# Stick-breaking attention: score bank kept in PSUM between the two score stages, and the head schedule around it

A Trainium2 kernel in raw Bass, reviewed for correctness before it was run.

## The reference

~~~python
import jax, jax.numpy as jnp
from jax import lax
import numpy as np
import jax
import jax.numpy as jnp
D_MODEL = 2048
BATCH = 1
SEQ = 256
DEPTH = 1
N_META = 16
SB_HEADS = 8
SB_HEAD_DIM = D_MODEL // 16
SB_WIDTH = SB_HEADS * SB_HEAD_DIM
POOL_WINDOWS = (2, 4, 8, 16)
POOL_GROUPS = len(POOL_WINDOWS)
POOL_WIDTH = D_MODEL // 2
POOL_GROUP_DIM = POOL_WIDTH // POOL_GROUPS
Q_BLOCK = 128
RMS_EPS = 1e-6
IN_SIZES = (SB_WIDTH, SB_WIDTH, SB_WIDTH, SB_WIDTH, POOL_WIDTH, POOL_WIDTH, D_MODEL, D_MODEL)
IN_COLS = sum(IN_SIZES)
def rmsnorm(x, gain):
    xf = x.astype(jnp.float32)
    y = xf * lax.rsqrt(jnp.mean(xf * xf, axis=-1, keepdims=True) + RMS_EPS)
    return (y * gain.astype(jnp.float32)).astype(x.dtype)
def stick_breaking_block(q_blk, k_pre, v_pre, q0):
    nq = q_blk.shape[1]
    nk = k_pre.shape[1]
    z = jnp.einsum('bqhd,bkhd->bhqk', q_blk.astype(jnp.float32), k_pre.astype(jnp.float32)) * (SB_HEAD_DIM ** -0.5)
    qpos = q0 + jnp.arange(nq)
    kpos = jnp.arange(nk)
    causal = kpos[None, :] < qpos[:, None]
    log_1m_beta = jnp.where(causal, jax.nn.log_sigmoid(-z), 0.0)
    between = lax.cumsum(log_1m_beta, axis=3, reverse=True) - log_1m_beta
    a = jnp.where(causal, jnp.exp(jax.nn.log_sigmoid(z) + between), 0.0)
    o = jnp.einsum('bhqk,bkhd->bqhd', a, v_pre.astype(jnp.float32))
    return o
def stick_breaking_attention(q, k, v):
    L = q.shape[1]
    bounds = [(0, N_META)] + [(s, min(s + Q_BLOCK, L)) for s in range(N_META, L, Q_BLOCK)]
    outs = [stick_breaking_block(q[:, s:e], k[:, :e], v[:, :e], s) for (s, e) in bounds]
    return jnp.concatenate(outs, axis=1)
def multiscale_pool(u):
    L = u.shape[1]
    wmax = max(POOL_WINDOWS)
    c = jnp.cumsum(jnp.pad(u, ((0, 0), (wmax, 0), (0, 0))), axis=1)
    steps = jnp.arange(1, L + 1, dtype=jnp.float32)[None, :, None]
    outs = []
    for g, w in enumerate(POOL_WINDOWS):
        sl = slice(g * POOL_GROUP_DIM, (g + 1) * POOL_GROUP_DIM)
        win_sum = c[:, wmax:, sl] - c[:, wmax - w:wmax - w + L, sl]
        cnt = jnp.minimum(steps, float(w))
        outs.append(win_sum / cnt - u[:, :, sl])
    return jnp.stack(outs, axis=2)
def hybrid_layer(x, gain, w_in, pool_w, pool_scale, w_attn_up, w_pool_up, w_out):
    B, L, _ = x.shape
    h = rmsnorm(x, gain)
    zin = h @ w_in.astype(h.dtype)
    cuts = np.cumsum(IN_SIZES)[:-1].tolist()
    q, k, v, g_attn, u, g_pool, m_attn, m_pool = jnp.split(zin, cuts, axis=-1)
    q = q.reshape(B, L, SB_HEADS, SB_HEAD_DIM)
    k = k.reshape(B, L, SB_HEADS, SB_HEAD_DIM)
    v = v.reshape(B, L, SB_HEADS, SB_HEAD_DIM)
    o_attn = stick_breaking_attention(q, k, v).reshape(B, L, SB_WIDTH)
    o_attn = (o_attn * jax.nn.silu(g_attn.astype(jnp.float32))).astype(x.dtype)
    y_attn = o_attn @ w_attn_up.astype(x.dtype)
    pooled = multiscale_pool(u.astype(jnp.float32))
    mixed = jnp.einsum('blgc,gcd->blgd', pooled, pool_w.astype(jnp.float32)).reshape(B, L, POOL_WIDTH)
    o_pool = (mixed * pool_scale.astype(jnp.float32) * jax.nn.silu(g_pool.astype(jnp.float32))).astype(x.dtype)
    y_pool = o_pool @ w_pool_up.astype(x.dtype)
    merged = jax.nn.sigmoid(m_attn) * y_attn + jax.nn.sigmoid(m_pool) * y_pool
    return x + merged @ w_out.astype(x.dtype)
def first_inputs(seed: int = 0) -> dict:
    key = jax.random.key(seed)
    ks = jax.random.split(key, 10)
    f32 = jnp.float32
    x = jax.random.normal(ks[0], (BATCH, SEQ, D_MODEL), f32)
    meta_tokens = jax.random.normal(ks[1], (N_META, D_MODEL), f32)
    norm_gain = 1.0 + 0.02 * jax.random.normal(ks[2], (DEPTH, D_MODEL), f32)
    w_in = jax.random.normal(ks[3], (DEPTH, D_MODEL, IN_COLS), f32) * D_MODEL ** -0.5
    pool_w = jax.random.normal(ks[4], (DEPTH, POOL_GROUPS, POOL_GROUP_DIM, POOL_GROUP_DIM), f32) * POOL_GROUP_DIM ** -0.5
    pool_scale = 1.0 + 0.1 * jax.random.normal(ks[5], (DEPTH, POOL_WIDTH), f32)
    w_attn_up = jax.random.normal(ks[6], (DEPTH, SB_WIDTH, D_MODEL), f32) * SB_WIDTH ** -0.5
    w_pool_up = jax.random.normal(ks[7], (DEPTH, POOL_WIDTH, D_MODEL), f32) * POOL_WIDTH ** -0.5
    w_out = jax.random.normal(ks[8], (DEPTH, D_MODEL, D_MODEL), f32) * D_MODEL ** -0.5
    final_gain = 1.0 + 0.02 * jax.random.normal(ks[9], (D_MODEL,), f32)
    return {"x": x, "meta_tokens": meta_tokens, "norm_gain": norm_gain, "w_in": w_in,
            "pool_w": pool_w, "pool_scale": pool_scale, "w_attn_up": w_attn_up,
            "w_pool_up": w_pool_up, "w_out": w_out, "final_gain": final_gain}
def first_block(x, meta_tokens, norm_gain, w_in, pool_w, pool_scale, w_attn_up, w_pool_up, w_out, final_gain):
    B = x.shape[0]
    meta = jnp.broadcast_to(meta_tokens.astype(x.dtype)[None], (B, N_META, x.shape[2]))
    hs = jnp.concatenate([meta, x], axis=1)
    for layer in range(DEPTH):
        hs = hybrid_layer(hs, norm_gain[layer], w_in[layer], pool_w[layer], pool_scale[layer],
                          w_attn_up[layer], w_pool_up[layer], w_out[layer])
    return rmsnorm(hs, final_gain)[:, N_META:]
CHUNK = 64
RET_HEADS = 8
RET_DK = D_MODEL // 16
RET_DV = D_MODEL // RET_HEADS
GDN_HEADS = 16
GDN_DK = D_MODEL // GDN_HEADS
GDN_DV = D_MODEL // GDN_HEADS
CONV_K = 4
XATTN_HEADS = 4
XATTN_DH = D_MODEL // XATTN_HEADS
MEM_TOKENS = 256
D_FF = 4 * D_MODEL
ROPE_THETA = 10000.0
NORM_EPS = 1e-6
GDN_QKV = 2 * GDN_HEADS * GDN_DK + GDN_HEADS * GDN_DV
IN_SPLITS = (RET_HEADS * RET_DK, RET_HEADS * RET_DK, RET_HEADS * RET_DV, RET_HEADS * RET_DV,
             GDN_QKV, GDN_HEADS, GDN_HEADS, GDN_HEADS * GDN_DV, D_MODEL, D_MODEL)
IN_WIDTH = sum(IN_SPLITS)
def rms_norm(x, g):
    xf = x.astype(jnp.float32)
    y = xf * lax.rsqrt(jnp.mean(xf * xf, axis=-1, keepdims=True) + NORM_EPS)
    return (y * g.astype(jnp.float32)).astype(x.dtype)
def l2_normalize(t):
    return t * lax.rsqrt(jnp.sum(t * t, axis=-1, keepdims=True) + 1e-6)
def rope(t, positions):
    d = t.shape[-1]
    inv_freq = 1.0 / (ROPE_THETA ** (jnp.arange(0, d, 2, dtype=jnp.float32) / d))
    ang = positions.astype(jnp.float32)[..., None] * inv_freq
    cos = jnp.cos(ang)[:, :, None, :]
    sin = jnp.sin(ang)[:, :, None, :]
    t1, t2 = t[..., : d // 2], t[..., d // 2:]
    return jnp.concatenate([t1 * cos - t2 * sin, t1 * sin + t2 * cos], axis=-1)
def to_chunks(t):
    b, s, h, d = t.shape
    return t.reshape(b, s // CHUNK, CHUNK, h, d).transpose(1, 0, 3, 2, 4)
def from_chunks(t):
    n, b, h, c, d = t.shape
    return t.transpose(1, 0, 3, 2, 4).reshape(b, n * c, h, d)
def causal_conv(t, w):
    c = t.shape[-1]
    return lax.conv_general_dilated(
        t, w.astype(t.dtype)[:, None, :], window_strides=(1,),
        padding=[(CONV_K - 1, 0)], dimension_numbers=("NWC", "WIO", "NWC"),
        feature_group_count=c)
def retention_chunked(q, k, v):
    b, _, h, dk = q.shape
    dv = v.shape[-1]
    idx = jnp.arange(CHUNK, dtype=jnp.float32)
    log_gamma = jnp.log1p(-jnp.exp2(-5.0 - jnp.arange(RET_HEADS, dtype=jnp.float32)))
    intra_decay = jnp.exp(log_gamma[:, None, None] * jnp.abs(idx[:, None] - idx[None, :]))
    q_decay = jnp.exp(log_gamma[:, None] * (idx + 1.0))[:, :, None]
    k_decay = jnp.exp(log_gamma[:, None] * (CHUNK - 1.0 - idx))[:, :, None]
    chunk_decay = jnp.exp(log_gamma * CHUNK)[:, None, None]
    def step(state, xs):
        q_i, k_i, v_i = xs
        scores = jnp.einsum("bhid,bhjd->bhij", q_i, k_i) * intra_decay
        o = (jnp.einsum("bhij,bhje->bhie", scores, v_i)
             + jnp.einsum("bhid,bhde->bhie", q_i * q_decay, state))
        state = state * chunk_decay + jnp.einsum("bhjd,bhje->bhde", k_i * k_decay, v_i)
        return state, o
    s0 = jnp.zeros((b, h, dk, dv), jnp.float32)
    _, o = lax.scan(step, s0, (to_chunks(q), to_chunks(k), to_chunks(v)))
    return from_chunks(o)
def gated_delta_chunked(q, k, v, g, beta):
    b, _, h, dk = q.shape
    dv = v.shape[-1]
    qc, kc, vc = to_chunks(q), to_chunks(k), to_chunks(v)
    gc = to_chunks(g[..., None])[..., 0]
    bc = to_chunks(beta[..., None])
    cum_g = jnp.cumsum(gc, axis=-1)
    causal = jnp.tril(jnp.ones((CHUNK, CHUNK), dtype=bool))
    strict = jnp.tril(jnp.ones((CHUNK, CHUNK), dtype=bool), -1)
    decay = jnp.exp(jnp.where(causal, cum_g[..., :, None] - cum_g[..., None, :], -jnp.inf))
    kb = kc * bc
    eye = jnp.eye(CHUNK, dtype=jnp.float32)
    m = jnp.where(strict, jnp.einsum("nbhid,nbhjd->nbhij", kb, kc) * decay, 0.0)
    t = lax.linalg.triangular_solve(eye + m, jnp.broadcast_to(eye, m.shape),
                                    left_side=True, lower=True, unit_diagonal=True)
    u = t @ (vc * bc)
    w = t @ (kb * jnp.exp(cum_g)[..., None])
    qk = jnp.einsum("nbhid,nbhjd->nbhij", qc, kc) * decay
    def step(state, xs):
        q_i, k_i, u_i, w_i, g_i, qk_i = xs
        v_new = u_i - w_i @ state
        o = (q_i * jnp.exp(g_i)[..., None]) @ state + qk_i @ v_new
        g_last = g_i[..., -1:]
        state = (state * jnp.exp(g_last)[..., None]
                 + jnp.einsum("bhcd,bhce->bhde", k_i * jnp.exp(g_last - g_i)[..., None], v_new))
        return state, o
    s0 = jnp.zeros((b, h, dk, dv), jnp.float32)
    _, o = lax.scan(step, s0, (qc, kc, u, w, cum_g, qk))
    return from_chunks(o)
def hybrid_mixer(h, positions, w_in, conv_w, a_log, dt_bias, ret_gn_g, gdn_norm_g, w_out):
    f32 = jnp.float32
    b, s, _ = h.shape
    proj = h @ w_in
    (rq, rk, rv, rg, gqkv, ga, gb, gz, gate_a, gate_b) = jnp.split(
        proj, np.cumsum(IN_SPLITS)[:-1].tolist(), axis=-1)
    rq = rope(rq.astype(f32).reshape(b, s, RET_HEADS, RET_DK), positions)
    rk = rope(rk.astype(f32).reshape(b, s, RET_HEADS, RET_DK), positions) * (RET_DK ** -0.5)
    rv = rv.astype(f32).reshape(b, s, RET_HEADS, RET_DV)
    yr = retention_chunked(rq, rk, rv)
    mu = jnp.mean(yr, axis=-1, keepdims=True)
    var = jnp.mean(jnp.square(yr - mu), axis=-1, keepdims=True)
    yr = (yr - mu) * lax.rsqrt(var + 1e-5) * ret_gn_g.astype(f32).reshape(RET_HEADS, RET_DV)
    yr = jax.nn.silu(rg.astype(f32)) * yr.reshape(b, s, RET_HEADS * RET_DV)
    gqkv = jax.nn.silu(causal_conv(gqkv, conv_w)).astype(f32)
    gq, gk, gv = jnp.split(gqkv, [GDN_HEADS * GDN_DK, 2 * GDN_HEADS * GDN_DK], axis=-1)
    gq = l2_normalize(gq.reshape(b, s, GDN_HEADS, GDN_DK)) * (GDN_DK ** -0.5)
    gk = l2_normalize(gk.reshape(b, s, GDN_HEADS, GDN_DK))
    gv = gv.reshape(b, s, GDN_HEADS, GDN_DV)
    beta = jax.nn.sigmoid(gb.astype(f32))
    log_a = -jnp.exp(a_log.astype(f32)) * jax.nn.softplus(ga.astype(f32) + dt_bias.astype(f32))
    yg = gated_delta_chunked(gq, gk, gv, log_a, beta)
    yg = yg * lax.rsqrt(jnp.mean(yg * yg, axis=-1, keepdims=True) + NORM_EPS) * gdn_norm_g.astype(f32)
    yg = jax.nn.silu(gz.astype(f32)) * yg.reshape(b, s, GDN_HEADS * GDN_DV)
    merged = jax.nn.sigmoid(gate_a.astype(f32)) * yr + jax.nn.sigmoid(gate_b.astype(f32)) * yg
    return merged.astype(h.dtype) @ w_out
def cross_attention(h, mem_n, w_q, w_kv, w_o):
    f32 = jnp.float32
    b, s, _ = h.shape
    q = (h @ w_q).reshape(b, s, XATTN_HEADS, XATTN_DH).astype(f32)
    k, v = jnp.split(mem_n @ w_kv, 2, axis=-1)
    k = k.reshape(b, -1, XATTN_HEADS, XATTN_DH).astype(f32)
    v = v.reshape(b, -1, XATTN_HEADS, XATTN_DH).astype(f32)
    scores = jnp.einsum("bshd,bmhd->bhsm", q, k) * (XATTN_DH ** -0.5)
    p = jax.nn.softmax(scores, axis=-1)
    o = jnp.einsum("bhsm,bmhd->bshd", p, v).reshape(b, s, D_MODEL).astype(h.dtype)
    return o @ w_o
def second_inputs(seed: int = 0) -> dict:
    key = jax.random.key(seed)
    ks = jax.random.split(key, 24)
    f32 = jnp.float32
    def dense(k, shape, fan_in):
        return jax.random.normal(k, shape, f32) * (fan_in ** -0.5)
    def gain(k, shape):
        return 1.0 + 0.02 * jax.random.normal(k, shape, f32)
    dt = jnp.exp(jax.random.uniform(ks[5], (DEPTH, GDN_HEADS), f32)
                 * (jnp.log(0.1) - jnp.log(0.001)) + jnp.log(0.001))
    return {
        "x": jax.random.normal(ks[0], (BATCH, SEQ, D_MODEL), f32),
        "mem": jax.random.normal(ks[1], (BATCH, MEM_TOKENS, D_MODEL), f32),
        "positions": jnp.broadcast_to(jnp.arange(SEQ, dtype=jnp.int32), (BATCH, SEQ)),
        "norm_mix_g": gain(ks[2], (DEPTH, D_MODEL)),
        "w_in": dense(ks[3], (DEPTH, D_MODEL, IN_WIDTH), D_MODEL),
        "conv_w": dense(ks[4], (DEPTH, CONV_K, GDN_QKV), CONV_K),
        "gdn_a_log": jnp.log(jax.random.uniform(ks[6], (DEPTH, GDN_HEADS), f32, 1.0, 16.0)),
        "gdn_dt_bias": dt + jnp.log(-jnp.expm1(-dt)),
        "ret_gn_g": gain(ks[7], (DEPTH, RET_HEADS * RET_DV)),
        "gdn_norm_g": gain(ks[8], (DEPTH, GDN_DV)),
        "w_out": dense(ks[9], (DEPTH, D_MODEL, D_MODEL), D_MODEL),
        "norm_x_g": gain(ks[10], (DEPTH, D_MODEL)),
        "norm_mem_g": gain(ks[11], (DEPTH, D_MODEL)),
        "w_xq": dense(ks[12], (DEPTH, D_MODEL, D_MODEL), D_MODEL),
        "w_xkv": dense(ks[13], (DEPTH, D_MODEL, 2 * D_MODEL), D_MODEL),
        "w_xo": dense(ks[14], (DEPTH, D_MODEL, D_MODEL), D_MODEL),
        "norm_ffn_g": gain(ks[15], (DEPTH, D_MODEL)),
        "w_ff1": dense(ks[16], (DEPTH, D_MODEL, D_FF), D_MODEL),
        "w_ff2": dense(ks[17], (DEPTH, D_FF, D_MODEL), D_FF),
        "norm_final_g": gain(ks[18], (D_MODEL,)),
    }
def second_block(x, mem, positions, norm_mix_g, w_in, conv_w, gdn_a_log, gdn_dt_bias,
              ret_gn_g, gdn_norm_g, w_out, norm_x_g, norm_mem_g, w_xq, w_xkv, w_xo,
              norm_ffn_g, w_ff1, w_ff2, norm_final_g):
    for l in range(DEPTH):
        h = rms_norm(x, norm_mix_g[l])
        x = x + hybrid_mixer(h, positions, w_in[l], conv_w[l], gdn_a_log[l], gdn_dt_bias[l],
                             ret_gn_g[l], gdn_norm_g[l], w_out[l])
        h = rms_norm(x, norm_x_g[l])
        mem_n = rms_norm(mem, norm_mem_g[l])
        x = x + cross_attention(h, mem_n, w_xq[l], w_xkv[l], w_xo[l])
        h = rms_norm(x, norm_ffn_g[l])
        x = x + jnp.square(jax.nn.relu(h @ w_ff1[l])) @ w_ff2[l]
    return rms_norm(x, norm_final_g)
def setup_inputs(seed=0):
    out = dict(first_inputs(seed))
    for name, value in second_inputs(seed + 1).items():
        if name != "x":
            out[name + "_2"] = value
    return out
def reference(
    x, meta_tokens, norm_gain, w_in, pool_w, pool_scale, w_attn_up, w_pool_up, w_out,
    final_gain, mem_2, positions_2, norm_mix_g_2, w_in_2, conv_w_2, gdn_a_log_2, gdn_dt_bias_2,
    ret_gn_g_2, gdn_norm_g_2, w_out_2, norm_x_g_2, norm_mem_g_2, w_xq_2, w_xkv_2, w_xo_2,
    norm_ffn_g_2, w_ff1_2, w_ff2_2, norm_final_g_2,
):
    x = first_block(
        x, meta_tokens, norm_gain, w_in, pool_w, pool_scale, w_attn_up, w_pool_up, w_out,
        final_gain,
    )
    return second_block(
        x, mem_2, positions_2, norm_mix_g_2, w_in_2, conv_w_2, gdn_a_log_2, gdn_dt_bias_2,
        ret_gn_g_2, gdn_norm_g_2, w_out_2, norm_x_g_2, norm_mem_g_2, w_xq_2, w_xkv_2, w_xo_2,
        norm_ffn_g_2, w_ff1_2, w_ff2_2, norm_final_g_2,
    )
_drawn_inputs = setup_inputs
def setup_inputs(seed=0):
    import zlib
    import numpy as np
    out = dict(_drawn_inputs(seed))
    spreads = {}
    factors = {'norm_gain': 4.155,
     'norm_mix_g_2': 3.348,
     'ret_gn_g_2': 8.0,
     'gdn_norm_g_2': 8.0,
     'norm_x_g_2': 8.0,
     'norm_mem_g_2': 8.0,
     'norm_ffn_g_2': 13.912,
     'norm_final_g_2': 7.729}
    for name, (base, spread) in spreads.items():
        noise = np.random.default_rng([zlib.crc32(name.encode()), seed]).standard_normal(out[name].shape)
        drawn = base * np.exp(spread * noise) if base else spread * noise
        out[name] = jnp.asarray(drawn.astype(out[name].dtype))
    for name, factor in factors.items():
        out[name] = (out[name] * factor).astype(out[name].dtype)
    return out
~~~

## The kernel before

This version passed the check below.

Parts that the change does not touch are left out, as marked.

~~~python
import numpy as np
import concourse.bass as bass
from concourse import mybir
ALU = mybir.AluOpType
ACT = mybir.ActivationFunctionType
F32 = mybir.dt.float32
F32R = mybir.dt.float32r
I32 = mybir.dt.int32
P = P_ = 128
D = 2048
NT = 16
T = 256
META = 16
L = T + META
UNIT = 2048
PI = float(np.pi)
def pairs():
    out = []
    def add(tag, i, src, c0, nu=2, r0=0, kt=8, nc=256):
        out.append((tag, i, src, r0, c0, nu, kt, nc))
    for j in range(4):
        add("u", j, "w_in", 4096 + 256 * j)
# ... lines 23 to 68 left out
VEC = {}
# ... lines 70 to 73 left out
NVEC = sum(n for _, n in VEC.values())
CON = {}
# ... lines 76 to 79 left out
NCON = sum(n for _, n in CON.values())
# ... lines 81 to 111 left out
class Ring:
    def __init__(self, places):
        self.places, self.turn, self.freed, self.held = list(places), 0, {}, set()
    def take(self):
        while True:
            self.turn += 1
            p = self.places[self.turn % len(self.places)]
            if p not in self.held:
                return p, self.freed.get(p)
    def free(self, p, name, value):
        self.held.discard(p)
        self.freed[p] = (name, value)
class Plan:
# ... lines 125 to 133 left out
RAW, SPL = 3, 3
COLS = [(0, 256, 0), (256, 400, 112), (400, 416, 240)]
def make_plan():
    P = Plan()
# ... lines 138 to 174 left out
    waiting = []
    def pair(kind, tag, ready, evac, half=False, lazy=False, hooks={}, defer=False):
        t, idx, src, r0, c0, nu, kt, nc = order[done["pair"]]
        assert t == tag, (t, tag)
# ... lines 179 to 182 left out
        for k in range(nu):
            j = done["unit"]
            done["unit"] += 1
            lo_to(2 * (j + SPL - 1))
            hi_to(j + SPL)
            if (j, 0) in hooks:
                hooks[j, 0]()
            add("mm", (j, 0))
            if (j, 1) in hooks:
                hooks[j, 1]()
            if half:
                slot()
            lo_to(2 * (j + SPL) - 1)
            add("mm", (j, 1))
            if k == 0:
                while waiting:
                    waiting.pop()()
            if k == nu - 1:
                def read():
                    name, value = evac(tag, idx, bank, last)
                    main.free(bank, name, value)
                if defer:
                    waiting.append(read)
                else:
                    read()
            slot()
            if not (lazy and k == nu - 1):
                lo_to(2 * (j + SPL))
    def evac(stage, idx, b, full, by="ev", **more):
        s = 0 if stage in ("u", "k", "v", "gab", "res", "rv", "mk", "mv") else up("sum")
        return add(stage, idx, b=b, full=full, sum=s, ev=up(by), **more)
    def emptied(r):
        return ("sum", r["sum"]) if r["sum"] else ("ev", r["ev"])
    load = lambda n: add("load_hs", n)
    load(0)
    load_to(1)
    load(1)
    load(2)
    load_to(2)
    load(3)
    add("load_con", 0)
    load_to(3)
    for k in range(NT):
        add("a1", k, hi=up("a_hi"), lo=up("a_lo"))
        if k == 1:
            lo_to(2)
    lo_to(4)
    for j in range(8):
        add("sq0", j, sq=up("nrm_act"), s=up("nrm_vec") if j else 0)
    P.sum0 = up("nrm_vec")
    add("fold0", 0)
    phase1 = ("a_lo", [at["a1", k]["lo"] for k in range(NT)])
    def first_factor():
        b, f = side.take()
        r = add("r0", 0, b=b, bf=f, full=up("nrm_pe"), a=up("nrm_act", 2), r=up("nrm_vec", 4))
        side.free(b, "nrm_vec", r["r"] - 3)
    def load_rest():
        add("load_rest", 0)
    hooks = {(1, 1): first_factor, (6, 0): load_rest}
    def ev_u(tag, j, bs, full):
        r = evac("u", j, bs, full, pool=up("pooled"))
        return emptied(r)
    for j in range(4):
        pair("W", "u", phase1, ev_u, hooks=hooks)
    def ev_gp(tag, j, bs, full):
        t, f = tmp.take()
        r = evac("gp", j, bs, full, t=t, tf=f, sig=up("sig"), g=up("gated"))
        tmp.free(t, "gated", r["g"])
        return emptied(r)
    for j in range(4):
        pair("T", "gp", phase1, ev_gp)
    def g_mix():
        for g in range(4):
            b, bf = side.take()
            t, tf = tmp.take()
            r = add("mix", g, b=b, bf=bf, t=t, tf=tf, full=up("mix_pe"), x=up("mix_x"), hi=up("b_hi"), lo=up("b_lo"))
            side.free(b, "mix_x", r["x"])
            tmp.free(t, "b_lo", r["lo"])
            yield
    tasks.append(g_mix())
    def ev_plain(stage):
        def f(tag, j, bs, full):
            return emptied(evac(stage, j, bs, full))
        return f
    def ev_v(tag, j, bs, full):
        r = evac("v", j, bs, full)
        tasks.append(g_v(j))
        return emptied(r)
    def g_v(j):
        yield
        for m in range(2):
            b, bf = side.take()
            r = add("vtr", 2 * j + m, b=b, bf=bf, full=up("vtr_pe"), v=up("vtr_vec"))
            side.free(b, "vtr_vec", r["v"])
        yield
    add("pad_k", 0)
    for j in range(4):
        pair("T", "q", phase1, ev_plain("q"))
    for j in range(4):
        pair("W", "k", phase1, ev_plain("k"))
    drain()
    add("pad_v", 0)
    for j in range(4):
        pair("W", "v", phase1, ev_v)
    def g_att(h):
        b, bf = side.take()
        r = add("att_z", h, b=b, bf=bf, full=up("att_pe"), s=up("att_act", 3), sp=up("att_sp"), spc=up("att_pool", 3))
        side.free(b, "att_sp", r["sp"])
        yield
        yield
        b, bf = side.take()
        r = add("att_e", h, b=b, bf=bf, full=up("att_pe"), a=up("att_act"), ac=up("att_pool", 3))
        side.free(b, "att_act", r["a"])
        yield
        b, bf = side.take()
        r = add("att_o", h, b=b, bf=bf, full=up("att_pe"), o=up("att_out"))
        side.free(b, "att_out", r["o"])
        yield
    def g_heads():
        live, h = [], 0
        while h < 8 or live:
            if h < 8:
                live.append(g_att(h))
                h += 1
            for x in list(live):
                if next(x, "end") == "end":
                    live.remove(x)
            yield
    drain()
    tasks.append(g_heads())
    gate = {}
    def ev_gate(stage):
        def f(tag, j, bs, full):
            t, tf = tmp.take()
            gate[0] = t
            return emptied(evac(stage, j, bs, full, t=t, tf=tf, sig=up("sig")))
        return f
    def ev_pu(tag, j, bs, full):
        r = evac("pu", j, bs, full, t=gate[0])
        tmp.free(gate[0], "ev", r["ev"])
        return emptied(r)
    phase_b1 = ("b_lo", [at["mix", k // 2]["lo"] for k in range(8)])
    for j in range(8):
        pair("T", "mp", phase1, ev_gate("mp"))
        pair("T", "pu", phase_b1, ev_pu)
    drain()
    P.pu_end = done["unit"]
    def ev_ga(tag, j, bs, full):
        t, tf = tmp.take()
        t2, tf2 = tmp.take()
        r = evac("ga", j, bs, full, t=t, tf=tf, t2=t2, tf2=tf2, sig=up("sig"), x=up("ga_x", 2), hi=up("b_hi"), lo=up("b_lo"))
        tmp.free(t2, "ga_x", r["x"] - 1)
        tmp.free(t, "b_lo", r["lo"])
        return emptied(r)
    for j in range(4):
        pair("T", "ga", phase1, ev_ga)
    def ev_au(tag, j, bs, full):
        t2, tf2 = tmp.take()
        r = evac("au", j, bs, full, t=gate[0], t2=t2, tf2=tf2, m=up("merged"))
        tmp.free(gate[0], "ev", r["ev"])
        tmp.free(t2, "merged", r["m"])
        return emptied(r)
    phase_b2 = ("b_lo", [at["ga", k // 2]["lo"] for k in range(8)])
    for j in range(8):
        pair("T", "ma", phase1, ev_gate("ma"))
        if j == 7:
            P.h_end = done["unit"]
            for k in range(7):
                add("a2", k, hi=up("a_hi"), lo=up("a_lo"))
        pair("T", "au", phase_b2, ev_au)
    add("a2", 7, hi=up("a_hi"), lo=up("a_lo"))
    P.layer1 = P.n["a_lo"]
    phase2 = ("a_lo", [at["a2", k // 2]["lo"] for k in range(NT)])
    late = []
    def nrm(name, k, first, twice=False):
        t, tf = tmp.take() if not first else (None, None)
        r = add("nrm", (name, k), t=t, tf=tf, x=P.xlast.get(k), sq=up("nrm_act", 2 if twice else 1), s=0 if first else up("nrm_vec"))
        if not first:
            tmp.free(t, "nrm_vec", r["s"])
    begun = set()
    def nrm_add(names, k):
        for name in names:
            nrm(name, k, name not in begun, name == "n2")
            begun.add(name)
    def flush(names):
        while late:
            nrm_add(names, late.pop(0))
    P.xlast = {}
    def ev_res(stage, names):
        def f(tag, idx, bs, full):
            j = idx[1] if isinstance(idx, tuple) else idx
            r = evac("res", (stage, idx), bs, full, j=j, before=P.xlast.get(j))
            P.xlast[j] = r["ev"]
            if names:
                late.append(j)
                if 1 < len(late) and j < 7:
                    nrm_add(names, late.pop(0))
            return emptied(r)
        return f
    def fold(name):
        add("fold", name, s=up("nrm_vec"))
    def finish(name, by="row"):
        b, bf = side.take()
        r = add("fin", name, by=by, b=b, bf=bf, full=up("nrm_pe"), a=up("nrm_act", 2), r=up("nrm_vec", 4))
        side.free(b, "nrm_vec", r["r"] - 3)
    add("begin2", 0, g12=up("nrm_vec"))
    def g_trig():
        add("trig", 0, v=up("trig_vec", 5))
        yield
        add("trig", 1, v=up("trig_vec", 4), a=up("trig_act"))
        yield
        add("trig", 2, v=up("trig_vec", 4), a=up("trig_act"))
        yield
    def early(stage, res, last, keys):
        def f():
            for k in keys:
                add(stage, k, used=last, res=res, hi=up("a_hi"), lo=up("a_lo"))
        return {(last, 0): f}
    def hooks_for(j, stage, res, keys, nu=2):
        return early(stage, res, done["unit"] + nu - 1, keys) if j else {}
    for j in range(8):
        if j == 2:
            tasks.append(g_trig())
        pair("T", "wo", phase2, ev_res("wo", ("n1", "n2")), lazy=j == 7, hooks=hooks_for(j == 7, "a3", "wo", range(8)))
        if 3 <= j < 7:
            for m in range(2):
                k = 2 * (j - 3) + m
                nrm("nm", k, k == 0)
    drain()
    fold("nm")
# ... lines 413 to 468 left out
    def g_ret(h):
# ... lines 470 to 485 left out
        r = add("rav", h, b=(b0, b1), bf=(f0, f1), full=up("ret_pe"), v=up("ret_vec", 8), a=up("ret_act", 2))
        side.held.update((b0, b1))
        yield
        r = add("rn", h, b=(b0, b1), v=up("ret_vec", 4))
# ... lines 490 to 505 left out
    def ev_gab(tag, j, bs, full):
        t, tf = tmp.take()
        r = evac("gab", j, bs, full, t=t, tf=tf)
        tmp.held.add(t)
        tasks.append(g_gab(t))
        return emptied(r)
    pair("G", "gab", phase3, ev_gab, half=True)
    P.cacc, P.used = None, {}
    def ev_conv(n):
        def f(tag, h, bs, full):
            if h == 0 and n == 0:
                add("begin_gdn", 0)
            r = evac("conv", (h, n), bs, full)
# ... lines 519 to 521 left out
    def g_conv(n, h):
# ... lines 523 to 525 left out
        t, tf = tmp.take()
        tmp.held.add(t)
        r = add("cvs", (h, n), t=t, tf=tf, a=up("cnv_act"))
        yield
# ... lines 530 to 548 left out
    def ev_gz(tag, h, bs, full):
        t, tf = tmp.take()
        tmp.held.add(t)
        tasks.append(g_gate("gz", h, t))
        return emptied(evac("gz", h, bs, full, t=t, tf=tf, sig=up("sig")))
# ... lines 554 to 558 left out
    def ev_gtb(tag, h, bs, full):
        t, tf = tmp.take()
        tmp.held.add(t)
        tasks.append(g_gate("gtb", h, t))
        return emptied(evac("gtb", h, bs, full, t=t, tf=tf, sig=up("sig")))
    def g_gdn(h):
# ... lines 565 to 568 left out
        side.free(b1, "gdn_vec", r["a1"])
        side.held.add(b2)
        yield
        b3, f3 = side.take()
# ... lines 573 to 609 left out
        for ch in range(4):
            if ch % 2 == 0:
                bv, fv = side.take()
                side.held.add(bv)
            r = add("g_v", (h, ch), b=bv, bf=fv if ch % 2 == 0 else None, p=up("gdn_pe"), v=up("gdn_vec"))
            if ch % 2 == 1:
# ... lines 616 to 626 left out
        t, tf = tmp.take()
        tmp.held.add(t)
        add("g_sq", h, t=t, tf=tf, a=up("gdn_act"))
        yield
# ... lines 631 to 645 left out
    for h in range(8):
# ... lines 647 to 649 left out
        if h == 7:
            td, f = tmp.take()
            tmp.held.add(td)
            add("diag", 0, t=td, tf=f, v=up("nrm_vec", 2))
        pair("T", "gz", phase3, ev_gz, half=True)
        if h == 7:
            for n in range(2):
                add("load_mb", n)
            b, f = side.take()
            side.held.add(b)
            r = add("rmem", 0, t=td, b=b, bf=f, full=up("nrm_pe"))
            tmp.free(td, "nrm_pe", r["full"])
# ... lines 662 to 751 left out
    for b in range(8):
        for j in range(4):
            pair("T", "f1", phase8, ev_f1, half=b == 0 and j == 0, defer=b == 0 and j == 0)
        phase_b = ("b_lo", [at["f1", (b, k // 2)]["lo"] for k in range(8)])
        for j in range(8):
# ... lines 757 to 761 left out
    for j in range(8):
        add("out", j, v=up("out_vec", 2))
    assert done["unit"] == len(units) and done["pair"] == len(order) and not tasks
    return P
def program(nc, A):
    P = make_plan()
    at, units = P.at, P.units
    sems = {}
    def S(name):
        if name not in sems:
            sems[name] = nc.alloc_semaphore("s_" + name)
# ... lines 773 to 795 left out
    AA = ar.get([P_, 2, NT * L], F32R, "AA")
    Ahi, Alo = AA[:, 0, :], AA[:, 1, :]
    X = ar.get([P_, NT, T], F32, "X")
# ... lines 799 to 807 left out
    BB = ar.get([P_, 2, 8 * T], F32R, "BB")
    Bhi = BB[:, 0, :].rearrange("p (a b) -> p a b", a=8)
    Blo = BB[:, 1, :].rearrange("p (a b) -> p a b", a=8)
    q0 = ar.off
    qT = ar.get([P_, 8, T], name="qT")
    kT = ar.get([P_, 8 * L + 112], name="kT")
    v = ar.get([P_, 3, 1024], name="v")
    Macc_end = ar.off + 4 * NT * T
    Macc = ar.get([P_, NT, T], name="Macc")
    spb = [ar.get([P_, 416], name=f"sp{i}") for i in range(3)]
    ab = [ar.get([P_, 416], name=f"att{i}") for i in range(2)]
    r0 = ar.get([P_, L], name="r0")
# ... lines 820 to 852 left out
    ST = ar.get([P_, 2, 384], name="ST")
# ... lines 854 to 891 left out
    HALF = [slice(0, 64), slice(64, 128)]
# ... lines 893 to 896 left out
    S_ = place(A_off + 4 * NT * L + 4 * NT * T, [P_, 2, 128], name="state")
# ... lines 898 to 916 left out
    double = [nc.alloc_psum_tensor(f"double{i}", [P_, 1024], F32) for i in range(2)]
    bank = {i: nc.alloc_psum_tensor(f"bank{i}", [P_, 512], F32) for i in range(2, 6)}
# ... lines 919 to 940 left out
    def X2(j):
        return flat(X[:, 2 * j:2 * j + 2, :])
    def half_of(j, k):
        w = units[j][2] * units[j][3] // 2
        return slice(k * w, (k + 1) * w)
    def A2(t, j):
        return t[:, 2 * j * T:2 * (j + 1) * T]
    def G2(h, s):
        return flat(Gt[h % 2][:, 2 * s:2 * s + 2, :])
    rx = r0[:, META:L].unsqueeze(1).broadcast_to([P_, 2, T])
    c2 = cosb[:, :].unsqueeze(1).broadcast_to([P_, 2, T])
    s2 = sinb[:, :].unsqueeze(1).broadcast_to([P_, 2, T])
    SC = float(512 ** -0.5)
    HS = [0] * 2 + [1] * 4 + [2] * 4 + [3] * 6
    HS_AT = [(0, 2), (2, 6), (6, 10), (10, 16)]
    TOKEN = {"mem": (fmem, "nm"), "tok": (ftok, "n2")}
    ROW = {"n1": rs1, "n3": rs, "n4": rs, "n5": rs}
    RET_END = P.n["ret_m"]
    gdn_end = at["g_end", 7]["m"]
    def tensor_program(q):
        asked = {}
        def free(f):
            if f:
                q.wait_ge(S(f[0]), f[1])
        def ones_sum(r, src, n):
            q.matmul(bank[r["b"]][:, 0:n], C("ones"), src, start=True, stop=True, skip_group_check=True).then_inc(S("nrm_pe"), 1)
        def mm_group(out, lhsT, rhs, start=True, stop=True):
            return q.matmul(out, lhsT, rhs, start=start, stop=stop, skip_group_check=True)
        def transpose(out, in_, ident=None):
            return q.transpose(out, in_, C("ident") if ident is None else ident)
        def operand(pr, a):
            if pr["ready"][0] == "b_lo":
                return BB[:, :, a * T:(a + 1) * T]
            if pr["kind"] == "W":
                o, n = a * L, L
            elif pr["tag"] in ("gp", "q", "mp", "ga", "ma"):
                o, n = a * L + META, T
            else:
                o, n = a * T, T
            return AA[:, :, o:o + n]
        def mm(key):
            j, half = key
            pi, k, kt, nc_ = units[j]
            pr = P.pairs[pi]
            kind, out = pr["kind"], double[pr["bank"]]
            if k == 0 and half == 0:
                free(pr["freed"])
            q.wait_ge(S("w_lo"), 2 * j + half + 1)
            s = j % SPL
            wh = whi[s][:, 0:kt * nc_].rearrange("p (t c) -> p t c", t=kt)
            wl = wlo[s][:, 0:kt * nc_].rearrange("p (t c) -> p t c", t=kt)
            for i in range(half * kt // 2, (half + 1) * kt // 2):
                a = k * kt + i
                name, ready = pr["ready"]
                if asked.get(name, 0) < ready[a]:
                    asked[name] = ready[a]
                    q.wait_ge(S(name), ready[a])
                both = operand(pr, a)
                hh, hl = both[:, 0, :], both[:, 1, :]
                first, last = k == 0 and i == 0, k == pr["nu"] - 1 and i == kt - 1
                for m in range(1 if kind == "G" else 2):
                    cs = slice(m * 128, (m + 1) * 128)
                    if kind == "W":
                        o = out[:, m * 512:m * 512 + L]
                        mm_group(o, wh[:, i, cs], hh, start=first, stop=False)
                        mm_group(o, wh[:, i, cs], hl, start=False, stop=False)
                        ins = mm_group(o, wl[:, i, cs], hh, start=False, stop=last)
                    elif kind == "N":
                        o = out[:, m * 512:(m + 1) * 512]
                        mm_group(o, hh[:, cs], wh[:, i, :], start=first, stop=False)
                        mm_group(o, hh[:, cs], wl[:, i, :], start=False, stop=False)
                        ins = mm_group(o, hl[:, cs], wh[:, i, :], start=False, stop=last)
                    else:
                        n, c = (nc_, slice(0, nc_)) if kind == "G" else (128, cs)
                        mm_group(out[0:n, m * 512:m * 512 + 2 * T], wh[:, i, c], both, start=first, stop=False)
                        ins = mm_group(out[0:n, m * 512:m * 512 + T], wl[:, i, c], hh, start=False, stop=last)
            if half == 1:
                ins.then_inc(S("w_used"), 1)
        def s_r0(_, r):
            free(r["bf"])
            q.wait_ge(S("ld_con"), 16)
            q.wait_ge(S("nrm_vec"), P.sum0)
            ones_sum(r, acc0[:, 0:L], L)
        def s_mix(g, r):
            free(r["bf"])
            q.wait_ge(S("ld_pw"), 16)
            q.wait_ge(S("pooled"), at["u", g]["pool"])
            for m in range(2):
                for k in range(2):
                    ins = mm_group(bank[r["b"]][:, m * T:(m + 1) * T], poolw[:, 2 * g + k, m * 128:(m + 1) * 128],
                                   pooled[:, 2 * g + k, :], start=m == 0 and k == 0, stop=k == 1)
            ins.then_inc(S("mix_pe"), 1)
        def s_vtr(h, r):
            free(r["bf"])
            q.wait_ge(S("pad"), 2)
            q.wait_ge(S("ev"), at["v", h // 2]["ev"])
            for k in range(3):
                o = h % 2 * L + k * 128
                ins = transpose(bank[r["b"]][:, k * 128:(k + 1) * 128], vst[:, o:o + 128])
            ins.then_inc(S("vtr_pe"), 1)
        def s_att_z(h, r):
            free(r["bf"])
            q.wait_ge(S("pad"), 1)
            q.wait_ge(S("ev"), at["k", min(h + 1, 7) // 2]["ev"])
            for k, (lo, hi, c) in enumerate(COLS):
                ins = mm_group(bank[r["b"]][:, lo:hi], kT[:, h * L + k * 128:h * L + (k + 1) * 128], qT[:, h, c:T])
            ins.then_inc(S("att_pe"), 1)
        def s_att_e(h, r):
            free(r["bf"])
            q.wait_ge(S("att_pool"), at["att_z", h]["spc"])
            sp = spb[h % 3]
            for k, (lo, hi, c) in enumerate(COLS):
                mm_group(bank[r["b"]][:, lo:hi], kT[:, h * L + k * 128:h * L + (k + 1) * 128], qT[:, h, c:T], stop=False)
                for k2 in range(k, 3):
                    lo2, hi2, c2_ = COLS[k2]
                    ins = mm_group(bank[r["b"]][:, lo + c2_ - c:hi], C("ntri") if k2 == k else C("nones"), sp[:, lo2:hi2],
                                   start=False, stop=k2 == 2)
            ins.then_inc(S("att_pe"), 1)
        def s_att_o(h, r):
            free(r["bf"])
            q.wait_ge(S("vtr_vec"), at["vtr", min(h + 1, 7)]["v"])
            q.wait_ge(S("att_pool"), at["att_e", h]["ac"])
            for k, (lo, hi, c) in enumerate(COLS):
                ins = mm_group(bank[r["b"]][:, c:T], v[:, k, h * 128:(h + 1) * 128], ab[h % 2][:, lo:hi], start=k == 0, stop=k == 2)
            ins.then_inc(S("att_pe"), 1)
        def s_fin(name, r):
            free(r["bf"])
            if r["by"] == "row":
                q.wait_ge(S("nrm_vec"), at["fold", name]["s"])
                ones_sum(r, acc[name][:, 0:T], T)
            else:
                src = TOKEN[name][1]
                q.wait_ge(S("nrm_vec"), P.mixed if name == "tok" else at["fold", src]["s"])
                for k in range(2):
                    ins = mm_group(bank[r["b"]][:, k:k + 1], acc[src][:, k * 128:(k + 1) * 128], C("ones")[:, 0:1])
                ins.then_inc(S("nrm_pe"), 1)
        def s_mixf(_, r):
            free(r["bf"])
            q.wait_ge(S("nrm_vec"), P.mixed)
            ones_sum(r, acc["n2"][:, 0:T], T)
        def s_gab1(_, r):
            free(r["bf"])
            q.wait_ge(S("ev"), at["gab", 0]["ev"])
            for k in range(2):
                ins = transpose(bank[r["b"]][:, 32 * k:32 * (k + 1)], tmps[r["t"]][0:32, k * 128:(k + 1) * 128], C("ident")[0:32, 0:32])
            ins.then_inc(S("gab_pe"), 1)
        def s_gab2(_, r):
            free(r["bf"])
            q.wait_ge(S("gab_vec"), at["gab1", 0]["v"])
            for k in range(2):
                mm_group(bank[r["b"]][:, k * 16:(k + 1) * 16], C("ltc"), la[:, k, :])
                ins = mm_group(bank[r["b"]][:, 32 + k * 16:32 + (k + 1) * 16], C("su"), la[:, k, :])
            ins.then_inc(S("gab_pe"), 1)
        def s_rope(key, r):
            h, n = key
            free(r["bf"])
            q.wait_ge(S("ev"), at[("rq", "rk")[n], h]["ev"])
            mm_group(bank[r["b"]][:, :], C("rot"), f2(rqk[h % 2][n])).then_inc(S("ret_pe"), 1)
        def s_rsc(key, r):
            h, e = key
            free(r["bf"])
            q.wait_ge(S("ret_vec"), at["rope", (h, 1)]["v"])
            mm_group(bank[r["b"]][:, 0:256], rr[1][:, e, 0:128], rr[0][:, e, :])
            mm_group(bank[r["b"]][:, 256:384], rr[1][:, e, 128:256], rr[0][:, e, 128:256]).then_inc(S("ret_pe"), 1)
        def s_rav(h, r):
            free(r["bf"][0])
            free(r["bf"][1])
            q.wait_ge(S("ev"), at["rv", h]["ev"])
            q.wait_ge(S("ret_vec"), at["rsc", (h, 1)]["v"])
            V_ = rv[h % 2]
            for e in range(2):
                b, cs = bank[r["b"][e]], slice(e * 256, (e + 1) * 256)
                mm_group(b[:, 0:256], ST[:, e, 0:128], V_[:, 0, cs])
                mm_group(b[:, 256:512], ST[:, e, 128:256], V_[:, 0, cs], start=True, stop=False)
                ins = mm_group(b[:, 256:512], ST[:, e, 256:384], V_[:, 1, cs], start=False, stop=True)
            ins.then_inc(S("ret_pe"), 1)
        def s_rtr(key, r):
            h, e = key
            free(r["bf"])
            q.wait_ge(S("ret_vec"), at["rn", h]["v"])
            for d in range(2):
                for n in range(2):
                    ins = transpose(bank[r["b"]][:, d * T + n * 128:d * T + (n + 1) * 128], yn[:, 2 * e + n, d * 128:(d + 1) * 128])
            ins.then_inc(S("ret_pe"), 1)
        def s_cvn(key, r):
            free(r["bf"])
            q.wait_ge(S("ones_r"), 1)
            q.wait_ge(S("cnv_act"), at["cvq", key]["a"])
            mm_group(bank[r["b"]][:, :], ones_r[:, :], cacc_r[:, :], start=True, stop=False)
            q.wait_ge(S("cnv_vec"), at["cvl", key]["lo"])
            mm_group(bank[r["b"]][:, :], ones_r[:, :], tmps_r[r["t"]][:, :], start=False, stop=True).then_inc(S("cnv_pe"), 1)
        def got(what, h):
            name, value = at["got", (what, h)]
            q.wait_ge(S(name), value)
        def s_g_dec(h, r):
            hd = [2 * h, 2 * h, 2 * h + 1, 2 * h + 1]
            k_ = qkv[1]
            free(r["f1"])
            q.wait_ge(S("gab_vec"), at["gab1", 0]["v"])
            for k in range(4):
                ins = mm_group(bank[r["b1"]][:, k * 128:(k + 1) * 128], la[:, k % 2, hd[k]:hd[k] + 1].broadcast_to([P_, 128]), C("ltc"))
            ins.then_inc(S("gdn_pe"), 1)
            free(r["f2"])
            got("k", h)
            for k in range(4):
                ins = mm_group(bank[r["b2"]][:, k * 128:(k + 1) * 128], k_[:, k, :], k_[:, k, :])
            ins.then_inc(S("gdn_pe"), 1)
        def s_g_mat(h, r):
            free(r["f3"])
            got("q", h)
            for k in range(4):
                ins = mm_group(bank[r["b3"]][:, k * 128:(k + 1) * 128], qkv[1][:, k, :], qkv[0][:, k, :])
            ins.then_inc(S("gdn_pe"), 1)
        def s_g_inv0(h, r):
            free(r["f1"])
            q.wait_ge(S("gdn_vec"), at["g_mat", h]["m"])
            for k in range(4):
                ins = transpose(bank[r["b1"]][:, k * 128:(k + 1) * 128], Mn[h % 2][:, k, :])
# ... lines 1159 to 1195 left out
        def s_g_v(key, r):
# ... lines 1197 to 1204 left out
            if ch:
                q.wait_ge(S("gdn_act"), at["g_w", h]["w"])
                q.wait_ge(S("gdn_vec"), at["g_o", (h, ch - 1)]["s"])
                for g in range(2):
                    ins = mm_group(b[rows, g * 128:(g + 1) * 128], Mn[s][:, 2 * g + t_, rows], S_[:, g, :], start=False, stop=True)
            ins.then_inc(S("gdn_pe"), 1)
        def s_g_o(key, r):
# ... lines 1212 to 1216 left out
            for g in range(2):
                o = bank[r["b1"]][:, g * 64:(g + 1) * 64]
                if ch:
                    mm_group(o, S_[:, g, :], qg[s][:, 2 * g + t_, rows], start=True, stop=False)
                ins = mm_group(o, vn[rows, g, :], qkt[s][rows, 2 * g + t_, rows], start=not ch, stop=True)
            ins.then_inc(S("gdn_pe"), 1)
# ... lines 1223 to 1251 left out
        def s_x_o(key, r):
# ... lines 1253 to 1261 left out
            ins.then_inc(S("xat_pe"), 1)
        own = {"r0": s_r0, "mix": s_mix, "vtr": s_vtr, "att_z": s_att_z, "att_e": s_att_e, "att_o": s_att_o, "fin": s_fin,
               "mixf": s_mixf, "gab1": s_gab1, "gab2": s_gab2, "rope": s_rope, "rsc": s_rsc, "rav": s_rav, "rtr": s_rtr,
               "cvn": s_cvn, "g_dec": s_g_dec, "g_mat": s_g_mat, "g_inv0": s_g_inv0, "g_up": s_g_up, "g_down": s_g_down,
# ... lines 1266 to 1272 left out
    def scalar_program(q):
# ... lines 1274 to 1315 left out
        def s_att_z(h, r):
            q.wait_ge(S("vtr_pe"), 8)
            if h >= 3:
                q.wait_ge(S("att_pe"), at["att_e", h - 3]["full"])
            q.wait_ge(S("att_pe"), r["full"])
            sp = spb[h % 3]
            q.activation(sp[:, :], bank[r["b"]][:, 0:416], ACT.Abs).then_inc(S("att_act"), 1)
            q.wait_ge(S("att_act"), r["s"] - 2)
            q.activation(sp[:, :], sp[:, :], ACT.Exp, scale=-1.0).then_inc(S("att_act"), 1)
            q.wait_ge(S("att_act"), r["s"] - 1)
            q.activation(sp[:, :], sp[:, :], ACT.Ln, bias=1.0).then_inc(S("att_act"), 1)
        def s_att_e(h, r):
            if h >= 2:
                q.wait_ge(S("att_pe"), at["att_o", h - 2]["full"])
            q.wait_ge(S("att_pe"), r["full"])
            q.activation(ab[h % 2][:, :], bank[r["b"]][:, 0:416], ACT.Exp).then_inc(S("att_act"), 1)
        def sigmoid_in_place(_, r):
            q.wait_ge(S("ev"), r["ev"])
# ... lines 1334 to 1511 left out
        def s_f1(i, r):
# ... lines 1513 to 1520 left out
            b_hi(i[1], r)
        own = {"hi": s_hi, "a1": s_a1, "sq0": s_sq0, "r0": s_r0, "gp": s_gp, "mix": s_mix, "att_z": s_att_z, "att_e": s_att_e,
               "mp": sigmoid_in_place, "ma": sigmoid_in_place, "ga": s_ga, "a2": s_a2, "nrm": s_nrm, "fin": s_fin, "mixf": s_mixf,
               "a3": gained("a3", lambda k: g12[:, k:k + 1]), "a5": gained("a5", lambda k: V("norm_x_g_2", k)),
# ... lines 1525 to 1533 left out
    def vector_program(q):
# ... lines 1535 to 1628 left out
        def s_q(j, r):
            if j == 0:
                q.wait_ge(S("a_lo"), NT)
            full(r)
            x = qT[:, 2 * j:2 * j + 2, :]
            summed(x, r)
            stt(x, x, float(128 ** -0.5), rx, ALU.mult, ALU.mult).then_inc(S("ev"), 1)
        def s_k(j, r):
            full(r)
            for m in range(2):
                h = 2 * j + m
                ins = tt(kT[:, h * L:(h + 1) * L], double[r["b"]][:, m * 512:m * 512 + L], r0[:, :], ALU.mult)
            ins.then_inc(S("ev"), 1)
        def s_v(j, r):
# ... lines 1643 to 1653 left out
        def s_att_z(h, r):
            q.wait_ge(S("att_act"), r["s"])
            sp = spb[h % 3][:, :]
            stt(sp, bank[r["b"]][:, 0:416], 0.0, sp, ALU.max, ALU.add).then_inc(S("att_sp"), 1)
        def s_att_o(h, r):
            q.wait_ge(S("att_pe"), r["full"])
            q.tensor_copy(qT[:, h, :], bank[r["b"]][:, 0:T]).then_inc(S("att_out"), 1)
        def gate_in(scale):
            def f(_, r):
# ... lines 1663 to 1674 left out
        def s_ga(j, r):
# ... lines 1676 to 1683 left out
            q.wait_ge(S("ga_x"), r["x"] - 1)
            tt(x, x, flat(qT[:, 2 * j:2 * j + 2, :]), ALU.mult).then_inc(S("ga_x"), 1)
            b_lo(j, r)
        def s_au(j, r):
# ... lines 1688 to 1757 left out
        def s_trig(n, r):
# ... lines 1759 to 1761 left out
            MAGIC = 12582912.0
            PI_IN = 3.1415925
# ... lines 1764 to 1920 left out
        def s_cvq(key, r):
            h, n = key
            if h and n:
                q.wait_ge(S("gdn_pe"), at["g_inv0", h - 1]["p2"])
            elif h:
# ... lines 1926 to 2005 left out
        def s_g_o(key, r):
            h, ch = key
            s, t_ = h % 2, ch // 2
            if ch < 3:
# ... lines 2010 to 2013 left out
                for g in range(2):
# ... lines 2015 to 2017 left out
                    else:
                        stt(S_[:, g, :], S_[:, g, :], elast[s][:, 2 * g + t_, ch % 2:ch % 2 + 1], src, ALU.mult, ALU.add).then_inc(S("gdn_vec"), 1)
            if h and ch == 0:
                q.wait_ge(S("gdn_m"), at["g_end", h - 1]["m"])
            q.wait_ge(S("gdn_pe"), r["p"])
# ... lines 2023 to 2114 left out
    def gpsimd_program(q):
        def causal(buf):
            for lo, n, b0 in ((0, 128, META), (256, 128, 0), (400, 16, 0)):
                q.affine_select(out=buf[:, lo:lo + n], in_=buf[:, lo:lo + n], compare_op=ALU.is_gt, fill=0.0, base=b0,
                                pattern=[[1, n]], channel_multiplier=-1).then_inc(S("att_pool"), 1)
        for stage, key in P.steps:
            r = at.get((stage, key))
            if stage == "pad_k":
                q.wait_ge(S("a_lo"), NT)
                q.wait_ge(S("nrm_vec"), at["r0", 0]["r"])
                q.memset(kT[:, 8 * L:8 * L + 112], 0.0).then_inc(S("pad"), 1)
            elif stage == "pad_v":
                q.wait_ge(S("b_lo"), at["mix", 3]["lo"])
                q.memset(vst[:, 2 * L:2 * L + 112], 0.0).then_inc(S("pad"), 1)
            elif stage == "att_z":
                q.wait_ge(S("att_sp"), r["sp"])
                causal(spb[key % 3])
            elif stage == "att_e":
                q.wait_ge(S("att_act"), r["a"])
                causal(ab[key % 2])
            elif stage == "begin2":
# ... lines 2136 to 2226 left out
def kernel(**inputs):
    import concourse.bacc as bacc
    from concourse.bass_utils import run_bass_kernel_spmd as run
    nc = bacc.Bacc("TRN2", target_bir_lowering=False, num_devices=1)
    arrays = layout(inputs)
    A = {k: nc.dram_tensor(f"in_{k}", a.shape, mybir.dt.from_np(a.dtype), kind="ExternalInput").ap() for k, a in arrays.items()}
    A["out"] = nc.dram_tensor("out_0", (P, NT, T), F32, kind="ExternalOutput").ap()
# ... lines 2234 to 2238 left out
~~~

## The change

The attention stage used to compute each head's q·k scores twice: once for the softplus, and again as the base onto which the suffix sums are accumulated. The new version leaves the scores of `att_z` in their PSUM bank, marks that bank as held, and lets `att_e` add the `ntri`/`nones` products straight onto them. This saves three matmuls and one bank allocation per head. Heads now start every second slot, so that only one score bank is held at a time.

~~~diff
--- before.py
+++ after.py
@@ -286,25 +286,25 @@
         pair("W", "v", phase1, ev_v)
     def g_att(h):
         b, bf = side.take()
         r = add("att_z", h, b=b, bf=bf, full=up("att_pe"), s=up("att_act", 3), sp=up("att_sp"), spc=up("att_pool", 3))
-        side.free(b, "att_sp", r["sp"])
-        yield
-        yield
-        b, bf = side.take()
-        r = add("att_e", h, b=b, bf=bf, full=up("att_pe"), a=up("att_act"), ac=up("att_pool", 3))
+        side.held.add(b)
+        yield
+        yield
+        r = add("att_e", h, b=b, full=up("att_pe"), a=up("att_act"), ac=up("att_pool", 3))
         side.free(b, "att_act", r["a"])
         yield
         b, bf = side.take()
         r = add("att_o", h, b=b, bf=bf, full=up("att_pe"), o=up("att_out"))
         side.free(b, "att_out", r["o"])
         yield
     def g_heads():
-        live, h = [], 0
+        live, h, slots = [], 0, 0
         while h < 8 or live:
-            if h < 8:
+            if h < 8 and slots % 2 == 0:
                 live.append(g_att(h))
                 h += 1
+            slots += 1
             for x in list(live):
                 if next(x, "end") == "end":
                     live.remove(x)
             yield
@@ -1042,16 +1042,14 @@
             free(r["bf"])
             q.wait_ge(S("pad"), 1)
             q.wait_ge(S("ev"), at["k", min(h + 1, 7) // 2]["ev"])
             for k, (lo, hi, c) in enumerate(COLS):
-                ins = mm_group(bank[r["b"]][:, lo:hi], kT[:, h * L + k * 128:h * L + (k + 1) * 128], qT[:, h, c:T])
+                ins = mm_group(bank[r["b"]][:, lo:hi], kT[:, h * L + k * 128:h * L + (k + 1) * 128], qT[:, h, c:T], start=k == 0, stop=k == 2)
             ins.then_inc(S("att_pe"), 1)
         def s_att_e(h, r):
-            free(r["bf"])
             q.wait_ge(S("att_pool"), at["att_z", h]["spc"])
             sp = spb[h % 3]
             for k, (lo, hi, c) in enumerate(COLS):
-                mm_group(bank[r["b"]][:, lo:hi], kT[:, h * L + k * 128:h * L + (k + 1) * 128], qT[:, h, c:T], stop=False)
                 for k2 in range(k, 3):
                     lo2, hi2, c2_ = COLS[k2]
                     ins = mm_group(bank[r["b"]][:, lo + c2_ - c:hi], C("ntri") if k2 == k else C("nones"), sp[:, lo2:hi2],
                                    start=False, stop=k2 == 2)
~~~

## The check

The check is the build for the chip, then a run in the instruction-level simulator with its race detector on. The run must end, and the outputs must be finite and agree with the reference within bounds. The ways it can end:

A. it passes
B. a data race: two accesses to the same memory (SBUF, PSUM or DRAM) that nothing orders, a PSUM bank conflict among them
C. a semaphore race: a wait that different increments can meet, or an increment or clear that is not ordered with a wait and can change what the wait sees
D. deadlock or hang: instructions wait on each other for ever, whether the build finds the cycle, the simulator stops, or the run times out
E. NaN or inf turns up in an output or on the way
F. wrong values: finite, but they differ from the reference by more than the check allows
G. a read of memory that was never written or still holds another tile's data, or an access out of bounds
H. the build refuses the kernel: no space, an operand or instruction that the hardware rules do not allow, or a check of the builder such as low-precision accumulation
I. the chip stops the program with an error

## The review, before the run

**Accumulation bits in the kept bank (highest risk).**
- `att_e` no longer has a matmul with start set, so it depends on the state `att_z` leaves.
- In `att_z`, `start=k==0` makes the first matmul clear the written bits of the whole 2 KiB bank and write columns 0:256.
- k=1 and k=2 go without start into 256:400 and 400:416. Those bits are clear, so they overwrite and set.
- The Trainium skill's PSUM page gives this bank-wide clear and says engine reads do not touch the bits. `s_mix` already relies on it with `start=m == 0 and k == 0`.
- Had start stayed True for every k, the later matmuls would have cleared the bits of 0:256, and `att_e` would have overwritten the scores. The edit avoids that.
- `att_e` targets are 0:256, 112:256, 240:256, 256:400, 384:400 and 400:416. All lie inside 0:416, on all 128 partitions, so every one adds.

**Stop flags.** Columns 0:400 are read with no stop of their own. `skip_group_check=True` is set, and the `T` projection already reads columns whose last matmul had `stop=False`.

**Who may touch the bank between the stages.**
- `side.held.add(b)` keeps `take()` off it, and `side.free(b, "att_act", r["a"])` discards the hold.
- Head h runs z at slot 2h, e at 2h+2 and o at 2h+3.
- At an even slot the older generator runs first, so e(h) releases before z(h+1) takes. At an odd slot, o(h-1) takes the next bank in the ring, which is not the held one.
- At most one of banks 2–5 is held, so `take()` cannot spin.
- `drain()` before `g_heads` leaves no other side-bank user in this phase.

**Order of reads and the second write.**
- Scalar Abs reads the bank first. Vector `stt` reads it after `att_act >= r["s"]`.
- GpSimd waits `att_sp`, and the tensor engine waits `att_pool >= at["att_z", h]["spc"]` before accumulating.
- Both readers are therefore finished, and the removed `free(r["bf"])` is not needed.
- The next owner waits on `att_act` at the Exp of `att_e`, which is the last read.

**Semaphore counts.**
- The tensor order is z0, e0, z1, o0, e1, z2, o1, and so on. `att_pe` values are assigned in that order.
- `att_act` rises 3 + 1 per head, so e(h) ends at 4(h+1).
- `att_pool` rises 3 + 3 per head, so z(h) ends at 6h+3 and e(h) at 6h+6.
- Each of these is incremented by one engine in step order. Every wait names the same step or an earlier one, so there is no cycle.

**Reused SBUF buffers.**
- `spb[h % 3]` is guarded by e(h-3) and `ab[h % 2]` by o(h-2). Both are emitted earlier in the new order.
- `qT[:, h, :]` is overwritten only after o(h), and `att_e` no longer reads it.

**Length of the phase.**
- Head 7 emits o at slot 17, and the generator ends at slot 18.
- `mp` with two units and `pu` with one, over eight pairs, should give 24 slots. Attention therefore still ends before `P.pu_end`, and `drain()` covers any rest.

**Later bank assignment.** The phase makes 16 takes with no skips, where it made 24 before. Both are 0 modulo 4, so the ring should come out at the same turn.

**Numerics.** Scores first, then the same suffix products in the same order, in fp32. The masked and padded rows hold what they held before.

**Least trusted.** The long-lived written bits in the held bank deserve the least trust, followed by omitted code that might depend on the old timing of the attention steps. In the code shown, no such dependence was found.

Chances: A 0.93, B 0.02, C 0.005, D 0.01, E 0.005, F 0.02, G 0.005, H 0.004, I 0.001.

Forecast: A.

## The result

The version passed the check. It also gave the right result on a Trainium2 chip.

## An earlier try

An earlier version of this change gave wrong values:

~~~text
output 0 (1, 256, 2048): relative error 1.217e+00 (under 2e-2 is asked for); farthest at (0, 120, 265): -22.167335510253906 for 23.599584579467773
~~~

From that version to this one:

~~~diff
--- before.py
+++ after.py
@@ -1037,19 +1037,19 @@
             for k in range(3):
                 o = h % 2 * L + k * 128
                 ins = transpose(bank[r["b"]][:, k * 128:(k + 1) * 128], vst[:, o:o + 128])
             ins.then_inc(S("vtr_pe"), 1)
         def s_att_z(h, r):
             free(r["bf"])
             q.wait_ge(S("pad"), 1)
             q.wait_ge(S("ev"), at["k", min(h + 1, 7) // 2]["ev"])
             for k, (lo, hi, c) in enumerate(COLS):
-                ins = mm_group(bank[r["b"]][:, lo:hi], kT[:, h * L + k * 128:h * L + (k + 1) * 128], qT[:, h, c:T])
+                ins = mm_group(bank[r["b"]][:, lo:hi], kT[:, h * L + k * 128:h * L + (k + 1) * 128], qT[:, h, c:T], start=k == 0, stop=k == 2)
             ins.then_inc(S("att_pe"), 1)
         def s_att_e(h, r):
             q.wait_ge(S("att_pool"), at["att_z", h]["spc"])
             sp = spb[h % 3]
             for k, (lo, hi, c) in enumerate(COLS):
                 for k2 in range(k, 3):
                     lo2, hi2, c2_ = COLS[k2]
                     ins = mm_group(bank[r["b"]][:, lo + c2_ - c:hi], C("ntri") if k2 == k else C("nones"), sp[:, lo2:hi2],
                                    start=False, stop=k2 == 2)
~~~

## Which parts matter

Each of these was run through the same check:

- the change without its part at lines 290 to 294 (from `side.free(b, "att_sp", r["sp"])`) of the kernel before: produced NaN or inf ("NonfiniteError: dt.float32@bank3_set:[[512, 128], [1, 416]]_acted has 55 nonfinite elements, 0.10329026442307693%")
- the change without its part at lines 1053 to 1053 (from `mm_group(bank[r["b"]][:, lo:hi], kT[:, h * L + k * 128:h * L + (k + 1)`) of the kernel before: passed the check

## Why

**What the second stage needs.** `att_e` now issues only matmuls with `start=False`. Its result is therefore scores plus suffix sums only if the bank still holds the scores and the written bits of every target column are set. Two parts of the change secure this.

**The bits.** In `att_z` the matmuls carry `start=k == 0, stop=k == 2`.
- As the Trainium skill's PSUM page states, a matmul with the start flag clears the bits of the whole 2 KiB bank in the quadrants it writes. One without it overwrites where a bit is clear and adds where it is set.
- So k=0 clears the bank and sets 0:256. Then k=1 and k=2 overwrite 256:400 and 400:416 and set those bits.
- After `att_z`, all of 0:416 is marked, and every output slice of `att_e` lies inside it.

**The earlier try decides this point.** It differed only in that line, with the start flag left at its default `True` for every k.
- There k=2 clears the whole bank and marks only 400:416.
- In `att_e`, the first product into 0:256 and the first into 256:400 then replace the scores instead of adding to them.
- Only 400:416 would still hold the full sum.
- The scores themselves stay readable after `att_z`, because only bits are cleared, so the softplus is right and the later exponent is wrong.
- The outcome was finite and wrong, with relative error 1.217.

**The bank.** `side.held.add(b)` keeps `Ring.take()` from handing the bank to another stage, and `side.free(b, "att_act", r["a"])` gives it back only at the Exp of `att_e`.
- The run without the part at lines 290 to 294 frees the bank early and takes a fresh one for `att_e`, while the matmuls still only accumulate.
- The scores are then in another bank, and the products land on whatever data and written bits an earlier owner left.
- That run stopped on 55 nonfinite elements in an activation over 416 columns of `bank3`. This fits the Exp of `att_e` overflowing on foreign contents.
- That version also lacks `free(r["bf"])` in the tensor program's `att_e`, so it does not separate the wrong bank from the missing wait. It does not pin the head either.

**The order of accesses in the kept bank.** Scalar Abs reads first. The vector `stt` waits for `S("att_act"), r["s"]`, GpSimd waits for `att_sp`, and the tensor engine waits for `S("att_pool"), at["att_z", h]["spc"]` before it adds. The Exp waits for `att_pe` at `r["full"]`. Every reader of the raw scores is done before the bank is written again, so no separate `free` is needed.

**The deleted score matmul.** Putting it back passed. Each k then restarts its own columns and finishes its sums before the next k clears the bits, and those sums stay within that k's `lo:hi`. The deletion therefore saves work and is not itself what keeps the numbers right. With that matmul present, the flags in `att_z` no longer matter to `att_e`.

**What stays open.** The new pacing, `slots % 2 == 0`, was not run without. The text shows that with it at most one score bank is held at a time. Whether a head per slot would also pass is not run, and neither is the gain in time.

## On a chip

A simulator pass alone leaves open whether the silicon's written bits follow the simulator's rule, and whether bits left by an earlier kernel matter. Here a run on a Trainium2 chip gave the right result, which closes this for that run. The code's `start=k == 0` clears the bank before anything depends on the bits, and the Trainium skill's PSUM page reports the same rule as measured on trn2.

## The review in hindsight

The forecast was right, and the deciding step was the bank-wide clear worked out column by column: "k=1 and k=2 go without start into 256:400 and 400:416. Those bits are clear, so they overwrite and set."

The review also wrote that, had start stayed True for every k, "the later matmuls would have cleared the bits of 0:256, and `att_e` would have overwritten the scores". The earlier try is that version, and it gave finite wrong values. The same loss also reaches 256:400, which the review did not mention.

The hold on the bank was the second sound step, with the order of `e(h)` and `z(h+1)` inside an even slot counted out. The run with that part left out failed, which fits the need for the hold and the single `take()`, though that run also lacks the removed wait.

Naming the long-lived written bits as least trusted was well placed. The slot count for `mp` and `pu` rests on unit counts in omitted lines, and the review hedged it only with "should give 24 slots". No real flaw is visible.

## What to carry to other kernels

When a PSUM bank is kept so that a later stage can add to it, list which columns have their written bit set at the end of the first stage. On trn2 a start flag clears the whole bank in the quadrants written, so check that no later matmul into those quadrants of the bank carries it while columns there still have to be added to. Check too that the allocator holds that same bank until the last read of the second stage, and that all readers of the first result finish before the accumulation begins.
